# A change to a kernel

A Trainium2 kernel in raw Bass. Each change is traced through the code before it is run; then its result is given, and at the end why.

## The inputs

From the reference program:

~~~python
D_MODEL = 1024
BATCH = 1
SEQ = 256
DEPTH = 2
N_MIXERS = 2
N_ATTN_LAYERS = (DEPTH + 1) // 2
N_HGRN_LAYERS = DEPTH // 2
ATT_HEADS = 16
ATT_HEAD_DIM = 64
ATT_KV_HEADS = 2
Q_LORA_RANK = 256
IDX_HEADS = 8
IDX_DIM = 128
INDEX_TOPK = 256
Q_BLOCK = 128
ATT_KV_DIM = ATT_KV_HEADS * ATT_HEAD_DIM
ATT_IN_DIM = Q_LORA_RANK + 2 * ATT_KV_DIM + IDX_DIM + IDX_HEADS
HGRN_EXPAND = 128
HGRN_HEADS = D_MODEL // HGRN_EXPAND
HGRN_F_DIM = HGRN_HEADS * HGRN_EXPAND
HGRN_V_DIM = D_MODEL // HGRN_HEADS
HGRN_CHUNK = 64
HGRN_IN_DIM = 2 * HGRN_F_DIM + D_MODEL + D_MODEL
D_FF = -(-8 * D_MODEL // (3 * 256)) * 256
ROPE_THETA = 500000.0
ATT_ROT_DIM = ATT_HEAD_DIM // 4
IDX_ROT_DIM = IDX_DIM // 4
DEEPNORM_ALPHA = (2 * DEPTH) ** 0.25
DEEPNORM_BETA = (8 * DEPTH) ** -0.25
LN_EPS = 1e-5
RMS_EPS = 1e-6
DEPTH_2 = 1
CHUNK = 64
GLA_HEADS = 4
GLA_DK = 128
GLA_DV = 256
GLA_LOWRANK = 16
GLA_GATE_TEMP = 16.0
MLA_HEADS = 8
MLA_Q_LORA = 384
MLA_KV_LORA = 256
MLA_NOPE = 128
def setup_inputs(seed=0):
    out = dict(first_inputs(seed))
    for name, value in second_inputs(seed + 1).items():
        if name != "x":
            out[name + "_2"] = value
    return out
def setup_inputs(seed=0):
    import zlib
    import numpy as np
    out = dict(_drawn_inputs(seed))
    spreads = {}
    factors = {'att_g_cq': 7.5,
     'att_g_ik': 7.673,
     'att_b_ik': 8.0,
     'hgrn_g_norm': 7.647,
     'gla_norm_2': 27.536,
     'q_norm_2': 8.0,
     'kv_norm_2': 8.0,
     'b_gate_2': 8.0,
     'post_mix_norm_2': 3.307,
     'pre_ffn_norm_2': 3.423,
     'post_ffn_norm_2': 17.106,
     'b_a2_2': 3.976}
    for name, (base, spread) in spreads.items():
        noise = np.random.default_rng([zlib.crc32(name.encode()), seed]).standard_normal(out[name].shape)
        drawn = base * np.exp(spread * noise) if base else spread * noise
        out[name] = __import__('jax').numpy.asarray(drawn.astype(out[name].dtype))
    for name, factor in factors.items():
        out[name] = (out[name] * factor).astype(out[name].dtype)
    return out
~~~

## The kernel

This version passes the check below. Parts that the changes do not touch are left out, as marked.

~~~python
import math
import numpy as np
import concourse.bass as bass
from concourse import mybir
from contextlib import ExitStack
F32 = mybir.dt.float32
F32R = mybir.dt.float32r
BF16 = mybir.dt.bfloat16
I32 = mybir.dt.int32
ALU = mybir.AluOpType
ACT = mybir.ActivationFunctionType
AX = mybir.AxisListType
T = 256
D = 1024
P = 128
KD = D // P
DFF = -(-8 * D // (3 * 256)) * 256
NF = DFF // P
ALPHA = float((2 * 2) ** 0.25)
LN_EPS, RMS_EPS = 1e-5, 1e-6
HEADS, HD, KVH = 16, 64, 2
IH, ID = 8, 128
TOPK = min(256, T // 4)
ROT, IROT = HD // 4 // 2, ID // 4 // 2
# ... lines 25 to 36 left out
IW = ID + IH
RING = 6
TW = 2048
class Signal:
    def __init__(self, sem):
        self.sem, self.n, self.read = sem, 0, {}
    def up(self, k=1):
        self.n += k
        return k
    def now(self):
        return self.n
    def due(self, engine, k=1):
        self.read[id(engine)] = self.read.get(id(engine), 0) + k
        return self.read[id(engine)]
# ... lines 51 to 54 left out
def weight_tiles(A):
    tiles, marks = [], {}
# ... lines 57 to 60 left out
    def columns(w, a, n):
        tiles.append(w.reshape(KD, P, -1)[:, :, a:a + n].transpose(1, 0, 2).reshape(P, -1))
# ... lines 63 to 70 left out
    def ffn(name, gate, up, down):
        mark(name)
        both = np.stack([gate.reshape(KD, P, NF // 2, 256), up.reshape(KD, P, NF // 2, 256)], axis=3)
        for p in range(NF // 2):
            for h in range(2):
                tiles.append(both[4 * h:4 * h + 4, :, p].transpose(1, 0, 2, 3).reshape(P, -1))
# ... lines 77 to 84 stand in the diff
    row_blocks("wo", A["att_w_o"][0])
    ffn("ffn0", A["ffn_w_gate"][0], A["ffn_w_up"][0], A["ffn_w_down"][0])
    w_h = A["hgrn_w_in"][0]
# ... lines 88 to 132 left out
def build(nc, A, out, marks):
    ctx = ExitStack()
    with ctx:
        def sb(name, shape, dt=F32):
            return ctx.enter_context(nc.sbuf_tensor(name, shape, dt))
        def sem(name):
            return ctx.enter_context(nc.semaphore(name))
        wh = sb("wh", [P, RING, TW], F32R)
        with nc.sbuf_tensor("stage", [P, RING, TW], F32) as stage:
            pass
        wl = sb("wl", [P, RING, TW], F32R)
        x_res = sb("x_res", [P, 2, D])
        xh = sb("xh", [P, KD, T], F32R)
        xl = sb("xl", [P, KD, T], F32R)
# ... lines 147 to 149 left out
        gt, inv24, inv_t = cst[:, 0:46], cst[:, 302:326], cst[:, 326:327]
# ... lines 151 to 159 left out
        small = sb("small", [P, 128])
        eps = sb("eps", [P, 2])
        ARENA = 18000
        with nc.sbuf_tensor("arena", [P, ARENA], F32) as arena:
            pass
        hh = sb("hh", [P, NF, T], F32R)
        hl = sb("hl", [P, NF, T], F32R)
# ... lines 167 to 184 left out
        qt, iqt = cut(4096, KD, T), cut(6144, KD, T)
        kr = cut(8192, 2, 256)
        kd = cut(8704, 2, KVH, 2, HD)
        kpad = cut(9216, KVH, 2, T)
        cq, cqt = cut(10240, 2, 256), cut(10752, 2, T)
        relus = cut(11264, IH, P), cut(0, IH, T)
        x_raw = cut(0, KD, T)
        dw = cut(13984, 2 * IH, P)
        score = cut(12800, 3 * P)
# ... lines 194 to 197 left out
        kit, kis = cut(16288, T), cut(16544, 2, P)
        tmp = cut(16800, 4, 256)
        causal = cut(17824, P)
# ... lines 201 to 205 left out
        LEV = 2 * 2 * T
# ... lines 207 to 225 left out
        lat, kx = cut(14752, 5, T), cut(17312, 2, 2, P)
        tmp2 = cut(13728, 4, T)
        rp = cut(14752, 4, 2 * T)
# ... lines 229 to 235 stand in the diff
        def signals(names):
            return [Signal(sem(n)) for n in names.split()]
        consts, reduced, xt_ps, xt_done, xh_done, x_ready, nh_done, nx_ready = signals(
            "consts reduced xt_ps xt_done xh_done x_ready nh_done nx_ready")
        gains_in = sem("gains_in")
        y0_ps, var_ready, rs_ready, xn_ready, x2_ready, h2_ready = signals(
# ... lines 242 to 251 stand in the diff
            "iq_rot iqt_ps iqt_done ix_ps relu_done q_copied taken best")
        q_rot, qt_ps, qt_done, sel_done = signals("q_rot qt_ps qt_done sel_done")
        lg_ps, lg_free, nmx_ready, p_ready, pn_ready, pt_ps, pts_done, ot_ps, oh_done = signals(
# ... lines 255 to 264 left out
        FIRST = dict(marks)
# ... lines 266 to 268 left out
        tiles = range(FIRST["end"])
        KQ = QL2 // P
        HR = MR // 2
        come = [16 * (n // RING + 1) for n in tiles]
# ... lines 273 to 293 stand in the diff
                his[0] += 1
        V = nc.vector
        mm = nc.tensor.matmul
        def mm3(out_, lhs, rhs, start, stop, skip=False):
            (lh, ll), (rh, rl) = lhs, rhs
            mm(out_, lh, rh, start=start, stop=False, skip_group_check=skip)
# ... lines 300 to 307 stand in the diff
            low_ready(pe, n)
            s = ring(n)
            for m, c in enumerate(m_cols):
                for k in range(kt):
                    o = k * width + c
                    if fresh and m == 0 and k % 2 == 0:
                        pe.wait_ge(fresh.sem, fresh.due(pe))
                    last = mm3(ps[:, b + m // 2, m % 2 * T:(m % 2 + 1) * T],
                               (wh[:, s, o:o + P], wl[:, s, o:o + P]), (xh[:, x0 + k, :], xl[:, x0 + k, :]),
                               k == 0, k == kt - 1)
            if done:
                last.then_inc(used, 1)
            return last
        def tile_b(pe, n, outs, kt=KD, width=256, cols=256, done=True, fresh=None):
            low_ready(pe, n)
            s = ring(n)
            for t, c, out_ in outs:
                x = slice(t * P, (t + 1) * P)
                for k in range(kt):
                    o = k * width + c
                    if fresh and (t, c) == outs[0][0:2] and k % fresh[1] == 0:
                        pe.wait_ge(fresh[0].sem, fresh[0].due(pe))
                    last = mm3(out_, (xh[:, k, x], xl[:, k, x]),
                               (wh[:, s, o:o + cols], wl[:, s, o:o + cols]), k == 0, k == kt - 1)
            if done:
                last.then_inc(used, 1)
            return last
        def rows_t(pe, n, t, bank, k_hi, k_lo, start, stop, src=None, halves=(0, 1)):
# ... lines 336 to 344 left out
        def setup_pool(pool):
# ... lines 346 to 359 left out
            nc.gpsimd.memset(causal, 3.4e38).then_inc(pool_step.sem, pool_step.up())
# ... lines 361 to 367 left out
        def setup_loads(act):
            nc.scalar.dma_start(pos_i, A["positions"], allow_slow_non_contiguous=True).then_inc(pos_in, 16)
            nc.scalar.dma_start(cst[:], A["consts"]).then_inc(c_in, 16)
        def late_loads(act):
            nc.scalar.dma_start(pos_t, A["positions_2"][0, :].partition_broadcast(P)).then_inc(late_in, 16)
            nc.scalar.dma_start(wa[:], A["w_a2_2"][0]).then_inc(late_in, 16)
        def setup_act2(act):
            act.wait_ge(reduced.sem, reduced.due(act))
            nc.scalar.activation(trig[:, :, :, :].rearrange("p c t f -> p (c t f)"),
                                 ang24.rearrange("p c f -> p (c f)"), ACT.Sin).then_inc(trig_done.sem, trig_done.up())
# ... lines 378 to 384 left out
        def step(dve, ins):
            ins.then_inc(dve_step.sem, dve_step.up())
            dve.wait_ge(dve_step.sem, dve_step.now())
        def reduce_angles(dve, x, n, y, width):
# ... lines 389 to 393 left out
            for part in TURN:
                step(dve, V.scalar_tensor_tensor(out=y if part is TURN[-1] else x, in0=n, scalar=-part, in1=x,
# ... lines 396 to 410 stand in the diff
            step(dve, V.tensor_copy(f24, pos_i))
            for t in range(2):
# ... lines 413 to 419 stand in the diff
            l0, l1, top = gt[:, 16:24], gt[:, 24:32], lb_x[:, 16:24]
            step(dve, V.tensor_tensor(top, l0, l1, ALU.max))
            V.tensor_tensor(lb_x[:, 0:8], l0, top, ALU.subtract)
            V.tensor_tensor(lb_x[:, 8:16], l1, top, ALU.subtract).then_inc(lb_in.sem, lb_in.up())
# ... lines 424 to 465 left out
            V.tensor_tensor(lb, lb, lb_x[:, 0:8], ALU.subtract).then_inc(dve_step.sem, dve_step.up())
            dve.wait_ge(dve_step.sem, dve_step.now())
            V.tensor_scalar(one_lb, lb, -1.0, 1.0, ALU.mult, ALU.add).then_inc(dve_step.sem, dve_step.up())
        def two(x, c):
            return x[:, 2 * c:2 * c + 2, :]
        def bank2(b):
            return ps[:, b, :].rearrange("p (k t) -> p k t", k=2)
        def bank4(b):
            return ps[:, b, :].rearrange("p (k n) -> p k n", k=4)
# ... lines 475 to 483 stand in the diff
            ).then_inc(x_ready.sem, x_ready.up())
        def rope(engine, step, done, scratch, x, cs, heads, half):
# ... lines 486 to 491 left out
            engine.tensor_tensor(m[3], lo_, sin, ALU.mult).then_inc(step.sem, step.up())
            engine.wait_ge(step.sem, step.now())
            engine.tensor_tensor(lo_, m[0], m[1], ALU.subtract)
            engine.tensor_tensor(up, m[2], m[3], ALU.add).then_inc(done.sem, done.up())
            engine.wait_ge(done.sem, done.now())
        def rope_ps(dve, done, x, cos, sin, half, to, m_ps, m_sb, scale=None):
            lo_, up = x[..., 0:half], x[..., half:2 * half]
            def times(out_, y, c):
                if scale is None:
                    return V.tensor_tensor(out_, y, c, ALU.mult)
                return V.scalar_tensor_tensor(out=out_, in0=y, scalar=scale, in1=c, op0=ALU.mult, op1=ALU.mult)
            times(m_ps[0], lo_, cos)
            times(m_sb[0], up, sin)
            times(m_ps[1], up, cos)
            step(dve, times(m_sb[1], lo_, sin))
            V.tensor_tensor(to[..., 0:half], m_ps[0], m_sb[0], ALU.subtract)
            V.tensor_tensor(to[..., half:2 * half], m_ps[1], m_sb[1], ALU.add).then_inc(done.sem, done.up())
        def cs_q(t):
            return trig[:, 0, t, 0:ROT], trig[:, 1, t, 0:ROT]
        def cs_i(t):
            return trig[:, 0, t, ROT:24], trig[:, 1, t, ROT:24]
        def heads_of(b, f):
            return ps[:, b:b + 2, :].rearrange("p b (h f) -> p (b h) f", f=f)
# ... lines 515 to 535 stand in the diff
                for c in range(2):
                    for k in range(2):
                        o = k * D + c * 512
                        last = mm3(ps[:, bank[c], :], (hh[:, 20 + k, x], hl[:, k, x]),
                                   (wh[:, s, o:o + 512], wl[:, s, o:o + 512]), k == 0, k == 1)
                return last
            def index_turn(t):
                pe.wait_ge(iq_done.sem, iq_done.due(pe))
# ... lines 544 to 585 stand in the diff
            for gr in range(KVH):
                for t in range(2):
                    last = nc.tensor.transpose(ps[:, 2, gr * T + t * P:gr * T + (t + 1) * P],
# ... lines 589 to 608 stand in the diff
                    b = 2 * (i % 2) + e
                    mm(ps[:, b, 0:P], qt[:, i, 0:P], kpad[:, gr, e, 0:P], start=True, stop=True)
                    last = mm(ps[:, b, P:3 * P], qt[:, i, P:T], kpad[:, gr, e, :], start=True, stop=True)
                return last
            def weighted(i, e, pt, last_of_pair):
                gr = (2 * i + e) // (HEADS // KVH)
                o = ps[e * HD:(e + 1) * HD, 6 + i % 2, :]
                val = [kr[:, t, P + gr * HD:P + (gr + 1) * HD] for t in range(2)]
# ... lines 617 to 623 stand in the diff
            last.then_inc(y0_ps.sem, y0_ps.up())
            for j in range(4):
# ... lines 626 to 632 stand in the diff
                    pe.wait_ge(x_ready.sem, x_ready.due(pe))
                for e in range(2):
                    last = weighted(i, e, pts[:, i % 2, e, :], e)
# ... lines 636 to 641 stand in the diff
                    logits(i + 2).then_inc(lg_ps.sem, lg_ps.up())
                pe.wait_ge(pn_ready.sem, pn_ready.due(pe))
                if i >= 1:
                    pe.wait_ge(pts_done.sem, pts_done.seen(pe) + 1)
                for e in range(2):
                    for c in range(3):
                        last = nc.tensor.transpose(ps[:, 4 + e, c * P:(c + 1) * P],
                                                   lg[i % 3][:, e, c * P:(c + 1) * P], ident[:])
                last.then_inc(pt_ps.sem, pt_ps.up())
                if i >= 1:
                    value(i - 1)
            value(pairs - 1)
            lg_free.skip(pe, 2)
# ... lines 655 to 677 left out
        def attend_dve(dve, pairs, scale, bias, outputs):
# ... lines 679 to 695 left out
            def normalised(i):
                dve.wait_ge(p_ready.sem, p_ready.due(dve))
                at = 24 + 8 * (i % 2)
                V.reciprocal(small[:, at + 4:at + 8], small[:, at:at + 4]).then_inc(dve_step.sem, dve_step.up())
# ... lines 700 to 717 left out
            pt_ps.skip(dve, pairs)
            dve.wait_ge(oh_done.sem, oh_done.due(dve))
# ... lines 720 to 725 stand in the diff
            ).then_inc(act_step.sem, act_step.up())
# ... lines 727 to 740 stand in the diff
            ).then_inc(act_step.sem, act_step.up())
# ... lines 742 to 804 stand in the diff
            for t in range(2):
                last = V.bn_aggr(small[:, 60 + 2 * t:62 + 2 * t], small[:, 40 + 6 * t:46 + 6 * t])
# ... lines 807 to 809 left out
            for t in range(2):
                last = V.tensor_scalar(ki[:, t, :], ki[:, t, :], small[:, 60 + 2 * t:61 + 2 * t],
                                       small[:, 70 + 2 * t:71 + 2 * t], ALU.subtract, ALU.mult)
# ... lines 813 to 823 stand in the diff
            m_sb = [tmp[:, j, 0:32].rearrange("p (t f) -> p t f", t=2) for j in range(2)]
            rope_ps(dve, dve_step, ki, cos, sin, IROT, kis, m_ps, m_sb)
            V.tensor_copy(kis[:, :, 2 * IROT:], ki[:, :, 2 * IROT:]).then_inc(kis_ready.sem, kis_ready.up())
            dve.wait_ge(kis_ready.sem, kis_ready.now())
            def index_rope(t):
                c_, s_ = (x.unsqueeze(1).to_broadcast([P, IH, IROT]) for x in cs_i(t))
                m0 = [ps[:, 0, P * j:P * (j + 1)].rearrange("p (h f) -> p h f", h=IH) for j in range(2)]
                m1 = [tmp[:, j, 0:P].rearrange("p (h f) -> p h f", h=IH) for j in range(2)]
                rope_ps(dve, iq_rot, heads_of(4 + 2 * t, P), c_, s_, IROT,
                        iq[:, t, :].rearrange("p (h f) -> p h f", h=IH), m0, m1, small[:, 4 + t:5 + t])
# ... lines 834 to 848 stand in the diff
                found = {}
                for t in ts:
                    if done[t]:
                        dve.wait_ge(taken.sem, done[t])
                    V.max(top8[:, t, :], score[:, halves[t][0]:halves[t][1]]).then_inc(best.sem, best.up())
                    found[t] = best.now()
                for t in ts:
                    x = score[:, halves[t][0]:halves[t][1]]
                    dve.wait_ge(best.sem, found[t])
# ... lines 858 to 890 stand in the diff
            attend_dve(dve, HEADS // 2, HD ** -0.5, sbias[:], outputs)
        def dsa_pool(pool):
# ... lines 893 to 906 left out
            pool.wait_ge(q_copied.sem, q_copied.due(pool))
# ... lines 908 to 923 left out
        def flip_act(act, t, bank):
            for b in range(2):
                act.wait_ge(xt_ps.sem, xt_ps.due(act))
                nc.scalar.activation(xh[:, 4 * b:4 * b + 4, t * P:(t + 1) * P], bank4(bank + b), ACT.Copy
                ).then_inc(xh_done.sem, xh_done.up())
        def flip_dve(dve, t, bank):
            for b in range(2):
                dve.wait_ge(xh_done.sem, xh_done.due(dve))
                to, of = (w[:, 4 * b:4 * b + 4, t * P:(t + 1) * P] for w in (xl, xh))
                V.tensor_tensor(to, bank4(bank + b), of.bitcast(F32), ALU.subtract
                ).then_inc(x_ready.sem, x_ready.up())
# ... lines 935 to 947 left out
        def root_act(act, t, which):
# ... lines 949 to 952 left out
            nc.scalar.activation(root_of(t), log_of(t), ACT.Exp, scale=-0.5).then_inc(rs_ready.sem, rs_ready.up())
# ... lines 954 to 985 left out
        def pre_act(act, t, bank):
# ... lines 987 to 996 left out
            for b in range(2):
                nc.scalar.activation(ps[:, bank + b, :], x_res[:, t, b * 512:(b + 1) * 512], ACT.Copy,
                                     scale=stat[:, 36 + t:37 + t]).then_inc(h2_ready.sem, h2_ready.up())
# ... lines 1000 to 1130 left out
        def hgrn_pe(pe):
# ... lines 1132 to 1155 left out
            def scores(h):
                j, e = h // 2, h % 2
                qs = [lev[:, l * LEV + e * T:l * LEV + (e + 1) * T] for l in range(8)]
                ks = [lev[:, l * LEV + (2 + e) * T:l * LEV + (3 + e) * T] for l in range(8)]
# ... lines 1160 to 1338 left out
        def hgrn_dve(dve):
# ... lines 1340 to 1376 left out
            def mask(h):
# ... lines 1378 to 1389 left out
            def norm(j):
                dve.wait_ge(hg_rs.sem, j + 1)
                dve.wait_ge(x_done.sem, HX_X.index(("g", j)) + 1)
                for e in range(2):
                    for t in range(2):
                        x = hgate[:, j, t, e * P:(e + 1) * P]
                        at = 16 + j % 2 * 4 + 2 * e + t
                        ins = V.scalar_tensor_tensor(out=x, in0=ps[:, 6, e * T + t * P:e * T + (t + 1) * P],
# ... lines 1398 to 1457 left out
        def layer_norms_dve(dve, last, banks, g, gains, pre=None):
# ... lines 1459 to 1629 left out
        def gla_dve(dve):
# ... lines 1631 to 1685 left out
            for h in range(GH):
# ... lines 1687 to 1693 left out
                for j in range(2):
                    ins = V.scalar_tensor_tensor(out=sg[:, 2 * h + j, :], in0=y[:, j, :], scalar=gt[:, 36 + j:37 + j],
# ... lines 1696 to 1717 left out
        def mla_pe(pe):
# ... lines 1719 to 1742 left out
            def logits(i):
# ... lines 1744 to 1753 left out
            def weighted(i, e, pt, _):
# ... lines 1755 to 1774 left out
        def mla_act(act):
            for i, (c0, c1) in enumerate(((GLR, GLR + QL2), (GLR + QL2, GLR + QL2 + KVL2))):
# ... lines 1777 to 1781 left out
                nc.scalar.activation(small[:, 4 + 2 * i:6 + 2 * i], small[:, 2 * i:2 * i + 2], ACT.Ln,
                                     scale=1.0 / (c1 - c0), bias=eps[:, 1:2]).then_inc(act_step.sem, act_step.up())
# ... lines 1784 to 1787 left out
                for t in range(2):
                    ins = nc.scalar.activation(tk[:, t, c0:c1], tk[:, t, c0:c1], ACT.Copy,
                                               scale=small[:, 4 + 2 * i + t:5 + 2 * i + t])
# ... lines 1791 to 1815 left out
        def mla_dve(dve):
# ... lines 1817 to 1836 left out
            V.tensor_copy(small[:, 80:82], small[:, 60:62]).then_inc(m_d.sem, m_d.up())
            dve.wait_ge(used, t_uq + 1)
# ... lines 1839 to 1847 left out
            V.tensor_copy(small[:, 80:82], small[:, 60:62]).then_inc(m_d.sem, m_d.up())
            for j, vb in enumerate((4, 0)):
                dve.wait_ge(used, t_ukv + j + 1)
# ... lines 1851 to 1855 left out
            V.tensor_copy(small[:, 80:82], small[:, 60:62]).then_inc(m_d.sem, m_d.up())
            def outputs(i):
                V.tensor_tensor(two(xl, i), bank2(6 + i % 2), two(xh, i).bitcast(F32), ALU.subtract
                ).then_inc(x_ready.sem, x_ready.up())
            attend_dve(dve, MH // 2, (MN + MR) ** -0.5, mbias[:], outputs)
            dve.wait_ge(gates_done.sem, 4)
            for c in range(5):
                if c < 4:
                    dve.wait_ge(used, t_mwo + c + 1)
# ... lines 1865 to 1869 left out
                if c:
                    dve.wait_ge(xh_done.sem, xh_done.due(dve))
                    V.tensor_tensor(hl[:, 12 + 2 * c:14 + 2 * c, :], bank2(3 + c), two(hh, c - 1).bitcast(F32),
                                    ALU.subtract).then_inc(x_ready.sem, x_ready.up())
# ... lines 1874 to 1885 left out
        def finish_sp(sp):
            for t in range(2):
                for c in range(2):
                    x = slice(c * 512, (c + 1) * 512)
                    sp.wait_ge(x2_ready.sem, 9 + 2 * t + c)
                    sp.dma_start(out[0, t * P:(t + 1) * P, x], x_res[:, t, x]).then_inc(stored, 16)
            sp.wait_ge(stored, 64)
# ... lines 1893 to 1900 stand in the diff
                load(sp, n)
            finish_sp(sp)
        @block.scalar
# ... lines 1904 to 1911 stand in the diff
            boundary_act(act, t_wo, (4, 6), 0)
            load_gain(act, 2, A["ln_g"][0, 1, :])
# ... lines 1914 to 1934 left out
        def _(pool):
# ... lines 1936 to 1943 left out
            pool.wait_ge(pn_ready.sem, HEADS // 2)
# ... lines 1945 to 1992 left out
    arrays["tiles"], marks = weight_tiles({k: np.asarray(arrays.pop(k)) for k in TILED})
# ... lines 1994 to 2002 left out
~~~

## The check

Each version is built for the chip and then run in the instruction-level simulator with its race detector on. The run must end, and the outputs must be finite and agree with the reference within bounds. A version can fail by a data race, a semaphore race, a deadlock, NaN or inf, wrong values, a read of memory that it has not written, or a refusal by the build. The simulator fills memory that was never written with NaN and refuses most reads of bytes that still belong to an earlier tile. The race detector takes semaphore waits and drains, with what follows from them, as order. Queue order serves between TensorE's matmuls and transposes, except in the row-tile case below; on another engine it does not order a compute instruction's write after an earlier compute instruction's read, whatever the distance. It also counts as data races, when nothing orders them, two engines on one PSUM bank and 32-partition quadrant, reads included; two matmuls from different row tiles of one tiling mode into one bank and quadrant; and two Pool instructions in which different Q7 cores both read or both write the same 16 partitions, the cores being counted from each operand's start partition. A wait on an engine's compute instruction covers its earlier compute instructions. Most reads of SBUF or PSUM bytes last written under another tensor's name are refused, padding included.

## Change 1, to the kernel above

~~~diff
--- before.py
+++ after.py
@@ -77,8 +77,8 @@
         row_blocks(name + "_down", down)
     w_att = A["att_w_in"][0]
     keys = w_att.reshape(KD, P, -1)[:, :, 512:648].transpose(1, 0, 2).reshape(P, -1)
+    columns(w_att, 0, 256)
     tiles.append(np.concatenate([keys, np.zeros((P, TW - KD * IW), keys.dtype)], axis=1))
-    columns(w_att, 0, 256)
     tiles.append(rows(A["att_w_iq"][0], 0, 2))
     columns(w_att, 256, 256)
     tiles.append(rows(A["att_w_uq"][0], 0, 2))
@@ -229,7 +229,7 @@
         ps = ctx.enter_context(nc.psum_tensor("ps", [P, 8, 512], F32))
         x_in, pos_in, c_in, stored = sem("x_in"), sem("pos_in"), sem("c_in"), sem("stored")
         late_in = sem("late_in")
-        xt_in = sem("xt_in")
+        xt_in, xt2_in, first_in = sem("xt_in"), sem("xt2_in"), sem("first_in")
         stage_in = [sem(f"stage_in{s}") for s in range(RING)]
         hi_done, lo_done, used = sem("hi_done"), sem("lo_done"), sem("used")
         act_step, dve_step, pool_step = Signal(sem("act_step")), Signal(sem("dve_step")), Signal(sem("pool_step"))
@@ -242,10 +242,11 @@
             "y0_ps var_ready rs_ready xn_ready x2_ready h2_ready")
         gu_ps, tp_ps, hh_done, v0_ps = signals("gu_ps tp_ps hh_done v0_ps")
         numbers, trig_done, reduced_t, trig_t_done = signals("numbers trig_done reduced_t trig_t_done")
-        (first_lo,) = signals("first_lo")
+        first_hi, first_lo = signals("first_hi first_lo")
+        HALF = TW // 2
         cqh_done, sq_done, ss_ps, rs_cq, iq_ps, iq_done, q_ps, q1_rot, q1_done, kr_done, kis_ready, k_rot = signals(
             "cqh_done sq_done ss_ps rs_cq iq_ps iq_done q_ps q1_rot q1_done kr_done kis_ready k_rot")
-        kd_ps, kpad_done, score_ps, scored = signals("kd_ps kpad_done score_ps scored")
+        kd_ps, kpad_done, score_ps, scored, dw_ready = signals("kd_ps kpad_done score_ps scored dw_ready")
         ki_var, ki_rstd, cq_ready, kd_ready, kt_ps, kt_ready = signals(
             "ki_var ki_rstd cq_ready kd_ready kt_ps kt_ready")
         iq_rot, iqt_ps, iqt_done, ix_ps, relu_done, q_copied, taken, best = signals(
@@ -273,21 +274,21 @@
         def load(sp, n):
             if n >= RING:
                 sp.wait_ge(used, n - RING + 1)
-            if n == 0:
-                sp.dma_start(stage[:, 0, 0:KD * IW], A["tiles"][0, :, 0:KD * IW]).then_inc(stage_in[0], 16)
+            if n == 1:
+                sp.dma_start(stage[:, 1, 0:KD * IW], A["tiles"][1, :, 0:KD * IW]).then_inc(stage_in[1], 16)
                 return
             sp.dma_start(stage[:, ring(n), :], A["tiles"][n]).then_inc(stage_in[ring(n)], 16)
         def ring(n):
             return n % RING
         def hi(act, n):
             act.wait_ge(stage_in[ring(n)], come[n])
-            part = slice(0, TW if n else KD * IW)
+            part = slice(0, KD * IW if n == 1 else TW)
             nc.scalar.activation(wh[:, ring(n), part], stage[:, ring(n), part], ACT.Copy).then_inc(hi_done, 1)
         def lo(pool, n):
             pool.wait_ge(hi_done, n + 1)
             nc.gpsimd.tensor_tensor(wl[:, ring(n), :], stage[:, ring(n), :], wh[:, ring(n), :].bitcast(F32),
                                     ALU.subtract).then_inc(lo_done, 1)
-        his = [0]
+        his = [1]
         def hi_until(act, n):
             while his[0] <= min(n, len(tiles) - 1):
                 hi(act, his[0])
@@ -300,8 +301,8 @@
             mm(out_, lh, rl, start=False, stop=False, skip_group_check=skip)
             return mm(out_, ll, rh, start=False, stop=stop, skip_group_check=skip)
         def low_ready(pe, n):
-            if n < 2:
-                pe.wait_ge(first_lo.sem, n + 1)
+            if n == 1:
+                pe.wait_ge(first_lo.sem, 3)
             else:
                 pe.wait_ge(lo_done, n - 1)
         def tile_a(pe, n, b, kt=KD, width=256, m_cols=(0, 128), x0=0, done=True, fresh=None):
@@ -396,15 +397,20 @@
                                                  op0=ALU.mult, op1=ALU.add))
             step(dve, V.tensor_scalar(y[:, 0:width], y[:, 0:width], math.pi / 2, None, ALU.add))
             return V.tensor_scalar(x, y, 3.1415925, -3.1415925, ALU.min, ALU.max)
-        def first_low(dve, n):
-            dve.wait_ge(hi_done, n + 1)
-            c = slice(0, TW if n else KD * IW)
+        def first_low(n, c):
             V.tensor_tensor(wl[:, n, c], stage[:, n, c], wh[:, n, c].bitcast(F32), ALU.subtract
             ).then_inc(first_lo.sem, first_lo.up())
         def setup_dve(dve):
-            for c in range(4):
-                x_lo(dve, c, x_raw)
-            first_low(dve, 0)
+            x_lo(dve, 0, x_raw)
+            x_lo(dve, 1, x_raw)
+            dve.wait_ge(first_hi.sem, 1)
+            first_low(0, slice(0, HALF))
+            x_lo(dve, 2, x_raw)
+            x_lo(dve, 3, x_raw)
+            dve.wait_ge(hi_done, 1)
+            first_low(0, slice(HALF, TW))
+            dve.wait_ge(hi_done, 2)
+            first_low(1, slice(0, KD * IW))
             dve.wait_ge(pos_in, 16)
             dve.wait_ge(c_in, 16)
             f24 = tmp[:, 0, 0:2]
@@ -413,7 +419,6 @@
                 last = V.tensor_scalar(ang24[:, 0, t * 24:(t + 1) * 24], inv24, f24[:, t:t + 1], None, ALU.mult)
             step(dve, last)
             step(dve, V.tensor_copy(ang24[:, 1, :], ang24[:, 0, :]))
-            first_low(dve, 1)
             reduce_angles(dve, ang24.rearrange("p c f -> p (c f)"), ps[:, 2, 0:96], ps[:, 2, 128:224], 48
             ).then_inc(reduced.sem, reduced.up())
         def setup_dve2(dve):
@@ -475,9 +480,18 @@
         def setup_x_act(act):
             nc.scalar.preload_act_table_set("natural_log_exp_and_others")
             setup_loads(act)
+            def x_hi(c):
+                nc.scalar.activation(two(xh, c), two(x_raw, c), ACT.Copy).then_inc(xh_done.sem, xh_done.up())
             act.wait_ge(xt_in, 16)
-            for c in range(4):
-                nc.scalar.activation(two(xh, c), two(x_raw, c), ACT.Copy).then_inc(xh_done.sem, xh_done.up())
+            x_hi(0)
+            x_hi(1)
+            act.wait_ge(first_in, 16)
+            nc.scalar.activation(wh[:, 0, 0:HALF], stage[:, 0, 0:HALF], ACT.Copy).then_inc(first_hi.sem, first_hi.up())
+            act.wait_ge(xt2_in, 16)
+            x_hi(2)
+            x_hi(3)
+            act.wait_ge(stage_in[0], 16)
+            nc.scalar.activation(wh[:, 0, HALF:TW], stage[:, 0, HALF:TW], ACT.Copy).then_inc(hi_done, 1)
         def x_lo(dve, c, src):
             dve.wait_ge(xh_done.sem, xh_done.due(dve))
             V.tensor_tensor(two(xl, c), two(src, c), two(xh, c).bitcast(F32), ALU.subtract
@@ -515,21 +529,28 @@
         def keep_warm(bank, count):
             for _ in range(count):
                 mm(ps[:, bank, 0:P], ident[:], ident[:], start=True, stop=True)
+        CQ_BANK = (0, 3)
+        Q_BANK = (1, 3, 4, 5)
         def dsa_pe(pe):
             pe.wait_ge(consts.sem, consts.due(pe, 2))
-            keep_warm(7, 14)
+            keep_warm(7, 9)
+            for half in range(2):
+                pe.wait_ge(first_lo.sem, half + 1)
+                pe.wait_ge(x_ready.sem, x_ready.due(pe, 2))
+                for m in range(2):
+                    for k in range(4 * half, 4 * half + 4):
+                        o = k * 256 + m * P
+                        last = mm3(ps[:, CQ_BANK[m], 0:T], (wh[:, 0, o:o + P], wl[:, 0, o:o + P]),
+                                   (xh[:, k, :], xl[:, k, :]), k == 0, k == KD - 1)
+            last.then_inc(used, 1)
+            low_ready(pe, 1)
             for t in range(2):
                 x = slice(t * P, (t + 1) * P)
                 for k in range(KD):
-                    if t == 0 and k == 0:
-                        pe.wait_ge(first_lo.sem, 1)
-                    if t == 0 and k % 2 == 0:
-                        pe.wait_ge(x_ready.sem, x_ready.due(pe))
                     o = k * IW
                     last = mm3(ps[:, 1, t * T:t * T + IW], (xh[:, k, x], xl[:, k, x]),
-                               (wh[:, 0, o:o + IW], wl[:, 0, o:o + IW]), k == 0, k == KD - 1)
+                               (wh[:, 1, o:o + IW], wl[:, 1, o:o + IW]), k == 0, k == KD - 1)
             last.then_inc(used, 1)
-            tile_a(pe, 1, 0)
             def query(n, t, bank):
                 low_ready(pe, n)
                 s, x = ring(n), slice(t * P, (t + 1) * P)
@@ -544,42 +565,56 @@
                 for h in range(IH):
                     last = nc.tensor.transpose(ps[:, 4 + 2 * t + h // 4, h % 4 * P:(h % 4 + 1) * P],
                                                iq[:, t, h * P:(h + 1) * P], ident[:])
-                last.then_inc(iqt_ps.sem, iqt_ps.up())
-            keep_warm(7, 6)
+                    if h % 4 == 3:
+                        last.then_inc(iqt_ps.sem, iqt_ps.up())
+            def keys_part(t, ks):
+                x = slice(t * P, (t + 1) * P)
+                for k in ks:
+                    o = k * 256
+                    last = mm3(ps[:, 2, t * T:(t + 1) * T], (xh[:, k, x], xl[:, k, x]),
+                               (wh[:, 3, o:o + T], wl[:, 3, o:o + T]), k == 0, k == KD - 1)
+                return last
+            def weigh(t, bank, width):
+                pe.wait_ge(dw_ready.sem, dw_ready.due(pe))
+                for h in range(IH):
+                    if h % (2 if t else 4) == 0:
+                        pe.wait_ge(relu_done.sem, relu_done.due(pe))
+                    last = mm(ps[:, bank, 0:width], dw[:, t * IH + h, :], relus[t][:, h, :], start=h == 0, stop=h == IH - 1)
+                last.then_inc(score_ps.sem, score_ps.up())
             pe.wait_ge(cq_ready.sem, cq_ready.due(pe))
-            query(2, 0, (4, 5)).then_inc(iq_ps.sem, iq_ps.up())
+            query(2, 1, (6, 7)).then_inc(iq_ps.sem, iq_ps.up())
             pe.wait_ge(sq_done.sem, sq_done.due(pe))
             for t in range(2):
                 for k in range(2):
                     last = mm(ps[:, 3, t:t + 1], cqt[:, k, t * P:(t + 1) * P], mean_hd[:, 0:1], start=k == 0, stop=k == 1)
             last.then_inc(ss_ps.sem, ss_ps.up())
-            query(2, 1, (6, 7)).then_inc(used, 1)
-            index_turn(0)
+            query(2, 0, (4, 5)).then_inc(used, 1)
             pe.wait_ge(kis_ready.sem, kis_ready.due(pe))
             for t in range(2):
                 last = nc.tensor.transpose(ps[:, 3, P + t * P:2 * P + t * P], kis[:, t, :], ident[:])
             last.then_inc(kt_ps.sem, kt_ps.up())
-            tile_b(pe, 3, [(0, 0, ps[:, 2, 0:T])], done=False)
+            low_ready(pe, 3)
+            keys_part(0, range(0, 4))
             index_turn(1)
             pe.wait_ge(kt_ready.sem, kt_ready.due(pe))
+            late = (1, 3, 6, 7)
+            for h in range(IH):
+                if h % 4 == 0:
+                    pe.wait_ge(iqt_done.sem, iqt_done.due(pe))
+                last = mm(ps[:, late[h // 2], h % 2 * T:(h % 2 + 1) * T], iqt[:, h, P:T], kit, start=True, stop=True)
+                if h % 2:
+                    last.then_inc(ix_ps.sem, ix_ps.up())
+            index_turn(0)
+            weigh(1, 0, T)
             pe.wait_ge(iqt_done.sem, iqt_done.due(pe, 2))
             for h in range(IH):
                 last = mm(ps[:, 4 + h // 4, h % 4 * P:(h % 4 + 1) * P], iqt[:, h, 0:P], kit[:, 0:P], start=True, stop=True)
                 if h % 4 == 3:
                     last.then_inc(ix_ps.sem, ix_ps.up())
-            pe.wait_ge(iqt_done.sem, iqt_done.due(pe, 2))
-            late = (1, 3, 6, 7)
-            for h in range(IH):
-                last = mm(ps[:, late[h // 2], h % 2 * T:(h % 2 + 1) * T], iqt[:, h, P:T], kit, start=True, stop=True)
-                if h % 2:
-                    last.then_inc(ix_ps.sem, ix_ps.up())
-            for t, (bank, width) in enumerate(((0, P), (4, T))):
-                for h in range(IH):
-                    if h % (2 if t else 4) == 0:
-                        pe.wait_ge(relu_done.sem, relu_done.due(pe))
-                    last = mm(ps[:, bank, 0:width], dw[:, t * IH + h, :], relus[t][:, h, :], start=h == 0, stop=h == IH - 1)
-                last.then_inc(score_ps.sem, score_ps.up())
-            tile_b(pe, 3, [(1, 0, ps[:, 2, T:2 * T])])
+            keys_part(0, range(4, KD))
+            weigh(0, 1, P)
+            keys_part(1, range(KD)).then_inc(used, 1)
+            pe.wait_ge(scored.sem, 2)
             query(4, 0, (1, 3)).then_inc(q_ps.sem, q_ps.up())
             query(4, 1, (6, 7)).then_inc(used, 1)
             pe.wait_ge(kd_ready.sem, kd_ready.due(pe, 2 * KVH))
@@ -589,20 +624,20 @@
                                                kd[:, t, gr, :, :].rearrange("p a b -> p (a b)"), ident[:])
             last.then_inc(kd_ps.sem, kd_ps.up())
             pe.wait_ge(q_rot.sem, q_rot.due(pe))
-            keep_warm(5, 4)
-            pe.wait_ge(q1_done.sem, q1_done.due(pe))
-            pe.wait_ge(scored.sem, 2)
-            for h in range(KD):
-                for t in range(2):
-                    last = nc.tensor.transpose(ps[:, 4 + h // 2, h % 2 * T + t * P:h % 2 * T + (t + 1) * P],
+            for t in range(2):
+                if t:
+                    pe.wait_ge(q1_done.sem, q1_done.due(pe))
+                for h in range(KD):
+                    last = nc.tensor.transpose(ps[:, Q_BANK[h // 2], h % 2 * T + t * P:h % 2 * T + (t + 1) * P],
                                                q[:, t, h * P:(h + 1) * P], ident[:])
-                if h % 2:
-                    last.then_inc(qt_ps.sem, qt_ps.up())
-            keep_warm(1, 8)
-            pe.wait_ge(kpad_done.sem, kpad_done.due(pe))
-            pe.wait_ge(qt_done.sem, qt_done.due(pe, 4))
-            pe.wait_ge(sel_done.sem, 1)
+                    if t and h % 2:
+                        last.then_inc(qt_ps.sem, qt_ps.up())
             def logits(i):
+                if i == 0:
+                    pe.wait_ge(kpad_done.sem, kpad_done.due(pe))
+                    pe.wait_ge(sel_done.sem, 1)
+                if i < 3:
+                    pe.wait_ge(qt_done.sem, (1, 2, 4)[i])
                 for e in range(2):
                     h = 2 * i + e
                     gr = h // (HEADS // KVH)
@@ -617,7 +652,7 @@
                 mm(o[:, 0:P], val[0], pt[:, 0:P], start=True, stop=True)
                 mm(o[:, P:T], val[0], pt[:, P:2 * P], start=True, stop=False)
                 return mm(o[:, P:T], val[1], pt[:, 2 * P:3 * P], start=False, stop=True)
-            attend_pe(pe, HEADS // 2, logits, weighted)
+            attend_pe(pe, HEADS // 2, logits, weighted, 11)
             pe.wait_ge(x_ready.sem, x_ready.due(pe, 2))
             for j in range(4):
                 last = rows_t(pe, t_wo + j, 0, 4, 2 * j, 2 * j, j == 0, j == 3)
@@ -626,7 +661,7 @@
                 rows_t(pe, t_wo + j, 1, 6, 2 * j, 2 * j, j == 0, j == 3).then_inc(used, 1)
                 if j == 2:
                     flip_pe(pe, 0, 4, x_res)
-        def attend_pe(pe, pairs, logits, weighted):
+        def attend_pe(pe, pairs, logits, weighted, warm=0):
             def value(i):
                 pe.wait_ge(pts_done.sem, pts_done.due(pe))
                 if i >= 2:
@@ -636,6 +671,7 @@
                 last.then_inc(ot_ps.sem, ot_ps.up())
             for i in range(2):
                 logits(i).then_inc(lg_ps.sem, lg_ps.up())
+            keep_warm(7, warm)
             for i in range(pairs):
                 if i + 2 < pairs:
                     pe.wait_ge(lg_free.sem, lg_free.due(pe))
@@ -720,6 +756,18 @@
             outputs(pairs - 1)
         def dsa_act(act):
             act.wait_ge(consts.sem, consts.due(act, 2))
+            act.wait_ge(used, 1)
+            act.wait_ge(c_in, 16)
+            for k in range(2):
+                last = nc.scalar.activation(hh[:, 20 + k, :], ps[:, CQ_BANK[k], 0:T], ACT.Copy, scale=gt[:, 44 + k:45 + k])
+            last.then_inc(cqh_done.sem, cqh_done.up())
+            hi_until(act, 3)
+            late_loads(act)
+            act.wait_ge(cq_ready.sem, cq_ready.due(act))
+            for k in range(2):
+                last = nc.scalar.activation(cqt[:, k, :], ps[:, CQ_BANK[k], 0:T], ACT.Square)
+            last.then_inc(sq_done.sem, sq_done.up())
+            setup_act2(act)
             nc.scalar.preload_act_table_set("natural_log_exp_and_others")
             act.wait_ge(ki_var.sem, ki_var.due(act))
             nc.scalar.activation(small[:, 66:70:2], small[:, 61:65:2], ACT.Ln, bias=eps[:, 0:1]
@@ -727,14 +775,6 @@
             act.wait_ge(act_step.sem, act_step.now())
             nc.scalar.activation(small[:, 70:74:2], small[:, 66:70:2], ACT.Exp, scale=-0.5
             ).then_inc(ki_rstd.sem, ki_rstd.up())
-            hi_until(act, 3)
-            act.wait_ge(used, 2)
-            act.wait_ge(c_in, 16)
-            for k in range(2):
-                last = nc.scalar.activation(hh[:, 20 + k, :], bank2(0)[:, k, :], ACT.Copy, scale=gt[:, 44 + k:45 + k])
-            last.then_inc(cqh_done.sem, cqh_done.up())
-            act.wait_ge(cq_ready.sem, cq_ready.due(act))
-            nc.scalar.activation(cqt, bank2(0), ACT.Square).then_inc(sq_done.sem, sq_done.up())
             hi_until(act, 4)
             act.wait_ge(ss_ps.sem, ss_ps.due(act))
             nc.scalar.activation(small[:, 2:4], ps[:, 3, 0:2], ACT.Ln, scale=0.5, bias=eps[:, 1:2]
@@ -742,63 +782,68 @@
             act.wait_ge(act_step.sem, act_step.now())
             nc.scalar.activation(small[:, 4:6], small[:, 2:4], ACT.Exp, scale=-0.5).then_inc(rs_cq.sem, rs_cq.up())
             act.wait_ge(rs_cq.sem, rs_cq.now())
+            hi_until(act, 5)
             def index_plain(t):
                 act.wait_ge(iq_rot.sem, iq_rot.due(act))
                 nc.scalar.activation(iq[:, t, :].rearrange("p (h f) -> p h f", h=IH)[:, :, 2 * IROT:],
                                      heads_of(4 + 2 * t, P)[:, :, 2 * IROT:], ACT.Copy, scale=small[:, 4 + t:5 + t]
                 ).then_inc(iq_done.sem, iq_done.up())
             def index_turned(t):
-                act.wait_ge(iqt_ps.sem, iqt_ps.due(act))
                 for b in range(2):
+                    act.wait_ge(iqt_ps.sem, iqt_ps.due(act))
                     nc.scalar.activation(iqt[:, 4 * b:4 * b + 4, t * P:(t + 1) * P], bank4(4 + 2 * t + b), ACT.Copy
                     ).then_inc(iqt_done.sem, iqt_done.up())
+            index_plain(1)
+            index_turned(1)
             index_plain(0)
-            index_plain(1)
+            for c, b in enumerate((1, 3, 6, 7)):
+                act.wait_ge(ix_ps.sem, ix_ps.due(act))
+                nc.scalar.activation(two(relus[1], c), bank2(b), ACT.Relu).then_inc(relu_done.sem, relu_done.up())
             index_turned(0)
-            hi_until(act, 5)
-            index_turned(1)
             hi_until(act, 6)
             for b in range(2):
                 act.wait_ge(ix_ps.sem, ix_ps.due(act))
                 nc.scalar.activation(relus[0][:, 4 * b:4 * b + 4, :], bank4(4 + b), ACT.Relu
                 ).then_inc(relu_done.sem, relu_done.up())
-            for c, b in enumerate((1, 3, 6, 7)):
-                act.wait_ge(ix_ps.sem, ix_ps.due(act))
-                nc.scalar.activation(two(relus[1], c), bank2(b), ACT.Relu).then_inc(relu_done.sem, relu_done.up())
             hi_until(act, 7)
             act.wait_ge(used, 4)
             nc.scalar.activation(kr, bank2(2), ACT.Copy).then_inc(kr_done.sem, kr_done.up())
-            act.wait_ge(q_ps.sem, q_ps.due(act))
-            for c in range(2):
-                last = nc.scalar.activation(q[:, 0, c * 512:(c + 1) * 512], ps[:, 1 + 2 * c, :], ACT.Copy,
-                                            scale=small[:, 4:5])
-            last.then_inc(q_copied.sem, q_copied.up())
             act.wait_ge(k_rot.sem, k_rot.due(act))
             for t in range(2):
                 for gr in range(KVH):
                     nc.scalar.activation(kd[:, t, gr, :, :],
                                          kr[:, t, gr * HD:(gr + 1) * HD].unsqueeze(1).to_broadcast([P, 2, HD]), ACT.Copy
                     ).then_inc(kd_ready.sem, kd_ready.up())
+            act.wait_ge(q_ps.sem, q_ps.due(act))
+            for c in range(2):
+                last = nc.scalar.activation(q[:, 0, c * 512:(c + 1) * 512], ps[:, 1 + 2 * c, :], ACT.Copy,
+                                            scale=small[:, 4:5])
+            last.then_inc(q_copied.sem, q_copied.up())
             hi_until(act, 8)
+            act.wait_ge(kd_ps.sem, kd_ps.due(act))
+            for e in range(2):
+                last = nc.scalar.activation(kpad[e * HD:(e + 1) * HD, :, e, :], bank2(2)[e * HD:(e + 1) * HD, :, :], ACT.Copy)
+            last.then_inc(kpad_done.sem, kpad_done.up())
             act.wait_ge(q1_rot.sem, q1_rot.due(act))
             nc.scalar.activation(q[:, 1, :].rearrange("p (h f) -> p h f", h=HEADS)[:, :, 2 * ROT:],
                                  heads_of(6, HD)[:, :, 2 * ROT:], ACT.Copy, scale=small[:, 5:6]
             ).then_inc(q1_done.sem, q1_done.up())
-            act.wait_ge(kd_ps.sem, kd_ps.due(act))
-            for e in range(2):
-                last = nc.scalar.activation(kpad[e * HD:(e + 1) * HD, :, e, :], bank2(2)[e * HD:(e + 1) * HD, :, :], ACT.Copy)
-            last.then_inc(kpad_done.sem, kpad_done.up())
             for c in range(4):
                 act.wait_ge(qt_ps.sem, qt_ps.due(act))
-                nc.scalar.activation(two(qt, c), bank2(4 + c), ACT.Copy).then_inc(qt_done.sem, qt_done.up())
+                nc.scalar.activation(two(qt, c), bank2(Q_BANK[c]), ACT.Copy).then_inc(qt_done.sem, qt_done.up())
             hi_until(act, 10)
             def outputs(i):
                 nc.scalar.activation(xh[:, i, :], ps[:, 6 + i % 2, 0:T], ACT.Copy
                 ).then_inc(oh_done.sem, oh_done.up())
             attend_act(act, HEADS // 2, HD ** -0.5, outputs)
         def dsa_dve(dve):
+            dve.wait_ge(cqh_done.sem, cqh_done.due(dve))
+            for k in range(2):
+                last = V.scalar_tensor_tensor(out=hl[:, k, :], in0=ps[:, CQ_BANK[k], 0:T], scalar=gt[:, 44 + k:45 + k],
+                                              in1=hh[:, 20 + k, :].bitcast(F32), op0=ALU.mult, op1=ALU.subtract)
+            last.then_inc(cq_ready.sem, cq_ready.up())
             ki = bank2(1)[:, :, 0:ID]
-            dve.wait_ge(used, 1)
+            dve.wait_ge(used, 2)
             for t in range(2):
                 last = V.bn_stats(small[:, 40 + 6 * t:46 + 6 * t], ki[:, t, :])
             step(dve, last)
@@ -813,11 +858,6 @@
             step(dve, last)
             step(dve, V.tensor_tensor(ki, ki, kg[:, 0:1, :].to_broadcast([P, 2, P]), ALU.mult))
             step(dve, V.tensor_tensor(ki, ki, kg[:, 1:2, :].to_broadcast([P, 2, P]), ALU.add))
-            dve.wait_ge(cqh_done.sem, cqh_done.due(dve))
-            for k in range(2):
-                last = V.scalar_tensor_tensor(out=hl[:, k, :], in0=bank2(0)[:, k, :], scalar=gt[:, 44 + k:45 + k],
-                                              in1=hh[:, 20 + k, :].bitcast(F32), op0=ALU.mult, op1=ALU.subtract)
-            last.then_inc(cq_ready.sem, cq_ready.up())
             dve.wait_ge(trig_done.sem, trig_done.due(dve))
             cos, sin = (trig[:, c, :, ROT:24] for c in range(2))
             m_ps = [ps[:, 2, 64 * j:64 * j + 32].rearrange("p (t f) -> p t f", t=2) for j in range(2)]
@@ -834,15 +874,16 @@
                 dve.wait_ge(iq_rot.sem, iq_rot.now())
             dve.wait_ge(iq_ps.sem, iq_ps.due(dve))
             dve.wait_ge(rs_cq.sem, rs_cq.due(dve))
+            index_rope(1)
+            dve.wait_ge(kt_ps.sem, kt_ps.due(dve))
+            V.tensor_copy(kit, ps[:, 3, P:3 * P]).then_inc(kt_ready.sem, kt_ready.up())
+            dve.wait_ge(used, 3)
             index_rope(0)
-            dve.wait_ge(used, 3)
-            index_rope(1)
-            for t in range(2):
+            for t in (1, 0):
                 for h in range(IH):
                     last = V.tensor_scalar(dw[:, t * IH + h, :], ident[:], wi[:, t, h:h + 1], None, ALU.mult)
-            step(dve, last)
-            dve.wait_ge(kt_ps.sem, kt_ps.due(dve))
-            V.tensor_copy(kit, ps[:, 3, P:3 * P]).then_inc(kt_ready.sem, kt_ready.up())
+                last.then_inc(dw_ready.sem, dw_ready.up())
+            dve.wait_ge(dw_ready.sem, 2)
             halves = ((0, P), (P, 3 * P))
             done = [None, None]
             def best_eight(ts):
@@ -858,33 +899,33 @@
                     V.match_replace(x, top8[:, t, :], x, TAKEN).then_inc(taken.sem, taken.up())
                     done[t] = taken.now()
             dve.wait_ge(score_ps.sem, score_ps.due(dve))
-            V.tensor_tensor(score[:, 0:P], ps[:, 0, 0:P], causal, ALU.min).then_inc(scored.sem, scored.up())
+            V.tensor_copy(score[:, P:2 * P], ps[:, 0, 0:P])
+            V.tensor_tensor(score[:, 2 * P:3 * P], ps[:, 0, P:T], causal, ALU.min).then_inc(scored.sem, scored.up())
             dve.wait_ge(scored.sem, 1)
-            for i in range(4):
+            for i in range(5):
+                best_eight((1,))
+            dve.wait_ge(score_ps.sem, score_ps.due(dve))
+            V.tensor_tensor(score[:, 0:P], ps[:, 1, 0:P], causal, ALU.min).then_inc(scored.sem, scored.up())
+            dve.wait_ge(scored.sem, 2)
+            for i in range(TOPK // 8 - 5):
+                best_eight((1, 0))
+            for i in range(5):
                 best_eight((0,))
-            dve.wait_ge(score_ps.sem, score_ps.due(dve))
-            V.tensor_copy(score[:, P:2 * P], ps[:, 4, 0:P])
-            V.tensor_tensor(score[:, 2 * P:3 * P], ps[:, 4, P:T], causal, ALU.min).then_inc(scored.sem, scored.up())
-            dve.wait_ge(scored.sem, 2)
-            for i in range(TOPK // 8 - 4):
-                best_eight((0, 1))
-            for i in range(4):
-                best_eight((1,))
-            dve.wait_ge(used, 5)
-            c_, s_ = (x.unsqueeze(1).to_broadcast([P, HEADS, ROT]) for x in cs_q(1))
-            m0 = [ps[:, 0, P * (j + 2):P * (j + 3)].rearrange("p (h f) -> p h f", h=HEADS) for j in range(2)]
-            m1 = [tmp[:, j, 0:P].rearrange("p (h f) -> p h f", h=HEADS) for j in range(2)]
-            rope_ps(dve, q1_rot, heads_of(6, HD), c_, s_, ROT,
-                    q[:, 1, :].rearrange("p (h f) -> p h f", h=HEADS), m0, m1, small[:, 5:6])
             dve.wait_ge(taken.sem, taken.now())
-            dve.wait_ge(q_copied.sem, 1)
-            mask = ps[:, 3, 0:3 * P]
+            mask = ps[:, 0, 0:3 * P]
             step(dve, V.tensor_scalar(mask, score, TAKEN, -BIG, ALU.not_equal, ALU.mult))
             V.tensor_copy(sbias[:, P:2 * P], mask[:, P:2 * P])
             V.tensor_tensor(sbias[:].rearrange("p (c t) -> p c t", c=3)[:, 0:3:2, :],
                             mask.rearrange("p (c t) -> p c t", c=3)[:, 0:3:2, :],
                             causal.unsqueeze(1).to_broadcast([P, 2, P]), ALU.min).then_inc(sel_done.sem, sel_done.up())
             dve.wait_ge(sel_done.sem, sel_done.now())
+            dve.wait_ge(used, 5)
+            c_, s_ = (x.unsqueeze(1).to_broadcast([P, HEADS, ROT]) for x in cs_q(1))
+            m0 = [ps[:, 0, P * j:P * (j + 1)].rearrange("p (h f) -> p h f", h=HEADS) for j in range(2)]
+            m1 = [tmp[:, j, 0:P].rearrange("p (h f) -> p h f", h=HEADS) for j in range(2)]
+            rope_ps(dve, q1_rot, heads_of(6, HD), c_, s_, ROT,
+                    q[:, 1, :].rearrange("p (h f) -> p h f", h=HEADS), m0, m1, small[:, 5:6])
+            dve.wait_ge(q1_rot.sem, q1_rot.now())
             def outputs(i):
                 V.tensor_tensor(xl[:, i, :], ps[:, 6 + i % 2, 0:T], xh[:, i, :].bitcast(F32), ALU.subtract
                 ).then_inc(x_ready.sem, x_ready.up())
@@ -1893,8 +1934,11 @@
         block = ctx.enter_context(nc.Block())
         @block.sync
         def _(sp):
-            sp.dma_start(x_raw, A["x_t"]).then_inc(xt_in, 16)
-            for n in range(RING):
+            sp.dma_start(x_raw[:, 0:4, :], A["x_t"][:, 0:4, :]).then_inc(xt_in, 16)
+            sp.dma_start(stage[:, 0, 0:HALF], A["tiles"][0, :, 0:HALF]).then_inc(first_in, 16)
+            sp.dma_start(x_raw[:, 4:8, :], A["x_t"][:, 4:8, :]).then_inc(xt2_in, 16)
+            sp.dma_start(stage[:, 0, HALF:TW], A["tiles"][0, :, HALF:TW]).then_inc(stage_in[0], 16)
+            for n in range(1, RING):
                 load(sp, n)
             sp.dma_start(x_res[:], A["x"][0].rearrange("(t p) d -> p t d", p=P)).then_inc(x_in, 16)
             for n in range(RING, len(tiles)):
@@ -1904,8 +1948,6 @@
         def _(act):
             setup_x_act(act)
             hi_until(act, 2)
-            late_loads(act)
-            setup_act2(act)
             dsa_act(act)
             load_gain(act, 0, A["ln_g"][0, 0, :])
             load_gain(act, 1, A["ln_b"][0, 0, :])
~~~

### Trace

1. Hunks in order.
- Weight list: tile 0 becomes w_att columns 0:256, tile 1 the keys.
- Semaphores xt2_in, first_in, first_hi and dw_ready are added; HALF = 1024.
- load/hi: the 1088-column case moves to n == 1; his starts at 1.
- low_ready: only n == 1 reads first_lo, at 3.
- first_low/setup_dve: halves of slot 0, then slot 1.
- setup_x_act: x and tile 0 converted by halves.
- dsa_pe: cq goes to banks 0 and 3 (CQ_BANK); the iq order becomes t=1 then t=0; index_turn(0) moves later; keys_part and weigh are added; Q_BANK = (1,3,4,5).
- attend_pe: a warm argument on bank 7.
- dsa_act/dsa_dve: reordered to match; mask goes to bank 0.
- SP: split DMAs; late_loads and setup_act2 move into dsa_act.

2. Tile 0. SP sends stage[:, 0, 0:1024] on first_in and 1024:2048 on stage_in[0], each +16. ACT waits for both and raises first_hi to 1, then hi_done to 1. his = [1] then makes hi(1) the second hi_done. come[0] = 16 is met by one DMA, and tile 6 expects 32. first_lo reaches 1, 2, 3, and PE waits for 1, 2 and, through low_ready(1), 3. x_ready is taken as 2, then 4. load(6) reuses slot 0 after used >= 1, which follows both halves. These counts agree.

3. Tile 1 holds KD * IW = 8 * 136 = 1088 columns. The DMA, hi and first_low all cover 0:1088. PE reads o = k*136, ending at 7*136+136 = 1088. No unwritten column is read. For n = 2, low_ready waits lo_done >= 1, the old value.

4. Can the interleaved cq groups clear each other's bits? m = 0 is in bank 0 and m = 1 in bank 3, each with start at k == 0 and stop at k == 7. The Trainium skill's PSUM page limits a first_mm clear to one bank and the written quadrants, so neither touches the other. keys_part(0, range(0, 4)) leaves a group open in bank 2; until range(4, KD), PE writes only banks 6, 7, 1, 3, 4, 5 and 0. Bank 2 stays intact.

5. Do ACT and DVE meet in banks 0 and 3 over cq? ACT copies after used >= 1 and raises cqh_done; DVE subtracts after it and raises cq_ready; ACT squares only after `act.wait_ge(cq_ready.sem, cq_ready.due(act))`. PE writes ps[:, 3, t:t+1] only after sq_done. Each handover has a wait.

6. The next user of bank 3. PE ends the sums with `last.then_inc(ss_ps.sem, ss_ps.up())`. ACT then runs `act.wait_ge(ss_ps.sem, ss_ps.due(act))` and `nc.scalar.activation(small[:, 2:4], ps[:, 3, 0:2], ACT.Ln, ...)`, a read of bank 3 on all 128 partitions. PE goes on with query(2, 0, (4, 5)), then `pe.wait_ge(kis_ready.sem, kis_ready.due(pe))`, then transposes into ps[:, 3, P + t * P:2 * P + t * P], also bank 3 on all partitions. Columns 0:2 and 128:384 differ, but the bank and quadrants are the same.

7. What orders the Ln before those transposes? In the old code index_turn(0) stood between them. Its iq_done comes from index_plain(0), which ACT issues after `act.wait_ge(rs_cq.sem, rs_cq.now())`, so iq_done covered the Ln. The change moves index_turn(0) past the late scores, and that wait goes with it.

8. Does kis_ready supply the order another way? It is raised by DVE after the ki normalisation and rope. In dsa_dve the ACT signals behind it are cqh_done, trig_done and the ki_var/ki_rstd exchange. ACT's order is cqh_done, hi to 3, Square, setup_act2 (trig_done), Ln and Exp for ki_rstd, hi_until(act, 4), wait ss_ps, then the bank 3 read. All those signals precede the read. DVE's `dve.wait_ge(rs_cq.sem, rs_cq.due(dve))` stands after kis_ready. Lines 807-809 are left out; a wait there on rs_cq or iq_done would duplicate the printed ones, and the printed flow puts the ki_var exchange in that place.

9. Do PE's other waits help? query(2, 0) waits on low_ready(2), lo_done >= 1, which rests on hi_done >= 3. hi(2) comes long before the Ln on ACT. PE's sq_done wait precedes ss_ps. No chain leads from the Ln to PE before the transposes. If hi_until(act, 4) is held up by tile 4's DMA, DVE can still finish kis and PE writes bank 3 while ACT reads it. The Trainium skill's PSUM page says any two different engines in one bank and quadrant collide, even at disjoint columns, and the check counts that as a race.

10. Correction to step 5: only the cq use of bank 3 is handed over fully; the ss read has a wait before it and none releasing the bank afterwards. The later writer of bank 3, the late scores at h = 2, waits kt_ready and iqt_done first; iqt_done follows ACT's Ln, so that one is safe.

11. Remaining score order: weigh(1) takes relu_done 1 to 4 and weigh(0) takes 5 and 6; ACT raises four for relus[1], then two for relus[0]. iqt_done is taken 1, 2, then 4; dw_ready 1, then 2. weigh(0) writes bank 1 after ACT's relu read, and query(4, 0) waits scored >= 2 before reusing bank 1. The iq and q offsets are left out, so whether relus[1] at 0:2048 meets iq[:, 0] cannot be settled here.

12. Deadlock: ACT's late setup_act2 needs reduced, which DVE raises before dsa_dve. DVE's wait for trig_done follows cq_ready and the ki_rstd exchange, both of which ACT can serve first. There is no cycle.

13. Attention: logits(0) waits kpad_done, sel_done and qt_done 1; logits(1) waits 2; logits(2) waits 4, all of qt_ps. q1_done comes before the t = 1 transposes, so DVE's bank 0 rope scratch is finished before bank 0 is written. Bank 7 warming follows q1_done. These close.

14. The finding is ACT's read of ps[:, 3, 0:2] against PE's kis transposes into bank 3, left unordered by moving index_turn(0). It follows from missing waits, so it does not depend on a particular schedule for an order-based detector. No earlier fault was found. The forecast is a data race by PSUM bank conflict.

Verdict before the run: it fails with a data race (chance of passing: 8 in 100).

### Result

The version failed with a data race.

~~~text
PsumBankConflict: PSUM bank conflict (core 0): PE WRITE(ps) and the earlier Activation READ(ps) both use PSUM bank 3, partitions 0-31, and nothing orders them: the earlier instruction is Activation instruction #22 and engine PE is only synchronized with Activation instructions through #20.
Prior Instruction I-436 : ACT Activation wait:S[ss_ps]>=1 out=[dt.float32@small_set+2:[[128, 128], [1, 2]]] in=[dt.float32@ps_set+1536:[[4096, 128], [1, 2]], dt.float32@eps_set+1:[[2, 128], [1, 1]], 0.5, 0] func=ActivationFunctionType.Ln  update:S[act_step]++1
Current Instruction I-3576 :  PE Matmult wait:S[kis_ready]>=1 out=[dt.float32@ps_set+1664:[[4096, 128], [1, 128]]] in=[dt.float32@ident_set:[[128, 128], [1, 128]], dt.float32@arena_set+16544:[[18000, 128], [1, 128]]] start_tensor_calc=True stop_tensor_calc=True is_transpose=True tile_size=(128, 128) tile_position=(0, 0) 
~~~

## Trying a fix

Steps 6 to 9 found it: the message's Activation I-436, the Ln waiting ss_ps, is ACT #22, while PE knows ACT only through #20 when I-3576 writes bank 3 from column 128 (1664 - 1536). The repair must order the Ln before those transposes; rs_cq does.

~~~diff
--- before.py
+++ after.py
@@ -590,4 +590,5 @@
             last.then_inc(ss_ps.sem, ss_ps.up())
             query(2, 0, (4, 5)).then_inc(used, 1)
+            pe.wait_ge(rs_cq.sem, 1)
             pe.wait_ge(kis_ready.sem, kis_ready.due(pe))
             for t in range(2):
~~~

rs_cq reaches 1 with the Exp that follows the Ln behind act_step, so the wait covers the bank 3 read. ACT needs only ss_ps, tile 4 and earlier DVE signals to get there, none of which needs these transposes, so no cycle appears. The absolute count changes no due value. Other printed bank handovers close. The main risk is a hidden overlap: relus[1] at 0:2048 is now written before index_turn(0) reads iq, whose offset is left out. Chance of passing: 80 in 100.

The patched version passed the check.

The run confirms that the wait clears the race and brings no deadlock; nothing ran on a chip. It cures the fault, holding the `kis` transposes until the Exp, slightly past the Ln; `index_turn(0)` stays moved. No other place to mend shows. "is now written before" overstates: no printed wait orders `relus[1]` before `index_turn(0)`.

## Why change 1 failed

The check and the Trainium skill's PSUM page give the rule: two engines may not meet in one bank and quadrant, even at disjoint columns; on the chip two such accesses at the same time raise a hardware error, and the reader mostly gets wrong data. Before the change, the `iq_done` wait in `index_turn(0)` protected these lines, because ACT issues `index_plain(0)` after waiting for `rs_cq`. A chip would be at risk whenever the two overlap; how often was not measured.

The trace in hindsight. The forecast was right. Steps 6 and 7 decided it and hold; steps 8 and 9 excluded the other chains. Step 12 is loosely worded: `cq_ready` is DVE's own signal, and ACT raises `trig_done` before it serves the `ki_rstd` exchange, not after; its finding of no cycle stands. Step 8 reasoned past left-out lines 807-809; the message settles that, since it puts PE's knowledge of ACT at #20. Step 9's tie of `lo_done` to `hi_done` rests on the Pool loop, which is left out. Step 11 left open whether `relus[1]` meets `iq[:, 0]`; the patched version, differing by one wait, passed, so the check found no race there. The passes over semaphore counts, deadlock and attention banks agree with that result too. No second fault was named, and none showed.

To carry over. When a reordering of PE work moves a block that contains a wait, check which reads and writes by other engines that wait covered, and look for a later PE write to the same PSUM bank and quadrant, disjoint columns included, that relied on it.
